# A change to a kernel

A Trainium2 kernel in Tile. Each change is traced through the code before it is run; then its result is given, and at the end why.

## The reference

~~~python
import math
import jax, jax.numpy as jnp
from jax import lax
import numpy as np
D_MODEL = 1024
BATCH = 1
SEQ = 512
DEPTH = 2
HEAD_DIM = 64
ROPE_THETA = 10000.0
BLOCK = 128
NORM_EPS = 1e-6
NEG_INF = -1e30
DA_HEADS = D_MODEL // (2 * HEAD_DIM)
DA_QK = DA_HEADS * 2 * HEAD_DIM
DA_V = DA_HEADS * 2 * HEAD_DIM
WINDOW = 128
SW_HEADS = D_MODEL // HEAD_DIM
SW_KV_HEADS = 4
SW_GROUP = SW_HEADS // SW_KV_HEADS
FFN_HIDDEN = ((8 * D_MODEL // 3 + 255) // 256) * 256
N_A = DEPTH // 2
N_B = DEPTH - N_A
kernel_name = 'yoco_diffattn_swa_sink_hybrid'
def rms_norm(x, g):
    xf = x.astype(jnp.float32)
    y = xf * lax.rsqrt(jnp.mean(xf * xf, axis=-1, keepdims=True) + NORM_EPS)
    return (y * g.astype(jnp.float32)).astype(x.dtype)
def rope_tables(positions):
    inv = 1.0 / (ROPE_THETA ** (jnp.arange(0, HEAD_DIM, 2, dtype=jnp.float32) / HEAD_DIM))
    ang = positions.astype(jnp.float32)[..., None] * inv
    return jnp.cos(ang), jnp.sin(ang)
def apply_rope(x, cos, sin):
    extra = x.ndim - 3
    shp = cos.shape[:2] + (1,) * extra + cos.shape[-1:]
    c = cos.reshape(shp)
    s = sin.reshape(shp)
    x1, x2 = jnp.split(x.astype(jnp.float32), 2, axis=-1)
    return jnp.concatenate([x1 * c - x2 * s, x2 * c + x1 * s], axis=-1).astype(x.dtype)
def swiglu(h, w_gate_up, w_down):
    g, u = jnp.split(h @ w_gate_up, 2, axis=-1)
    return (jax.nn.silu(g) * u) @ w_down
def diff_attention(h, cos, sin, w_qkv, q_norm, k_norm, lam_p, subln, w_o, layer_idx):
    B, S, _ = h.shape
    lambda_init = 0.8 - 0.6 * math.exp(-0.3 * layer_idx)
    q, k, v = jnp.split(h @ w_qkv, [DA_QK, 2 * DA_QK], axis=-1)
    q = apply_rope(rms_norm(q.reshape(B, S, DA_HEADS, 2, HEAD_DIM), q_norm), cos, sin)
    k = apply_rope(rms_norm(k.reshape(B, S, DA_HEADS, 2, HEAD_DIM), k_norm), cos, sin)
    v = v.reshape(B, S, DA_HEADS, 2 * HEAD_DIM)
    lp = lam_p.astype(jnp.float32)
    lam = jnp.exp(jnp.sum(lp[0] * lp[1])) - jnp.exp(jnp.sum(lp[2] * lp[3])) + lambda_init
    scale = 1.0 / math.sqrt(HEAD_DIM)
    nb = S // BLOCK
    qb = jnp.moveaxis(q.reshape(B, nb, BLOCK, DA_HEADS, 2, HEAD_DIM), 1, 0)
    kpos = jnp.arange(S)
    def one_block(args):
        qblk, i = args
        s = jnp.einsum('bqhcd,bkhcd->bhcqk', qblk, k).astype(jnp.float32) * scale
        qpos = i * BLOCK + jnp.arange(BLOCK)
        causal = kpos[None, :] <= qpos[:, None]
        p = jax.nn.softmax(jnp.where(causal, s, NEG_INF), axis=-1)
        a = p[:, :, 0] - lam * p[:, :, 1]
        return jnp.einsum('bhqk,bkhe->bqhe', a.astype(v.dtype), v)
    o = lax.map(one_block, (qb, jnp.arange(nb)))
    o = jnp.moveaxis(o, 0, 1).reshape(B, S, DA_HEADS, 2 * HEAD_DIM)
    o = rms_norm(o, subln) * (1.0 - lambda_init)
    return o.reshape(B, S, DA_V) @ w_o
def shared_kv(x, cos, sin, kv_norm, w_kv, k_norm):
    B, S, _ = x.shape
    k, v = jnp.split(rms_norm(x, kv_norm) @ w_kv, 2, axis=-1)
    k = apply_rope(rms_norm(k.reshape(B, S, SW_KV_HEADS, HEAD_DIM), k_norm), cos, sin)
    v = v.reshape(B, S, SW_KV_HEADS, HEAD_DIM)
    nb = S // WINDOW
    def band(t):
        tp = jnp.pad(t, ((0, 0), (WINDOW, 0), (0, 0), (0, 0))).reshape(B, nb + 1, WINDOW, SW_KV_HEADS, HEAD_DIM)
        return jnp.concatenate([tp[:, :-1], tp[:, 1:]], axis=2)
    return band(k), band(v)
def swa_sink_attention(h, cos, sin, w_q, q_norm, sinks, w_o, kw, vw):
    B, S, _ = h.shape
    nb = S // WINDOW
    q = (h @ w_q).reshape(B, S, SW_KV_HEADS, SW_GROUP, HEAD_DIM)
    q = apply_rope(rms_norm(q, q_norm), cos, sin)
    qb = q.reshape(B, nb, WINDOW, SW_KV_HEADS, SW_GROUP, HEAD_DIM)
    s = jnp.einsum('bnqhgd,bnkhd->bnhgqk', qb, kw).astype(jnp.float32) * (1.0 / math.sqrt(HEAD_DIM))
    qi = jnp.arange(WINDOW)[:, None]
    kj = jnp.arange(2 * WINDOW)[None, :]
    in_band = (kj > qi) & (kj <= qi + WINDOW)
    valid = in_band[None] & ((jnp.arange(nb)[:, None, None] > 0) | (kj >= WINDOW)[None])
    s = jnp.where(valid[None, :, None, None], s, NEG_INF)
    sink = sinks.astype(jnp.float32).reshape(SW_KV_HEADS, SW_GROUP)[None, None, :, :, None, None]
    m = jnp.maximum(jnp.max(s, axis=-1, keepdims=True), sink)
    e = jnp.exp(s - m)
    p = e / (jnp.sum(e, axis=-1, keepdims=True) + jnp.exp(sink - m))
    o = jnp.einsum('bnhgqk,bnkhd->bnqhgd', p.astype(vw.dtype), vw)
    return o.reshape(B, S, SW_HEADS * HEAD_DIM) @ w_o
def setup_inputs(seed: int = 0) -> dict:
    key = jax.random.key(seed)
    ks = jax.random.split(key, 24)
    f32 = jnp.float32
    def w(k, shape, fan_in):
        return jax.random.normal(k, shape, f32) * (fan_in ** -0.5)
    def gain(k, shape):
        return 1.0 + 0.02 * jax.random.normal(k, shape, f32)
    x = jax.random.normal(ks[0], (BATCH, SEQ, D_MODEL), f32)
    offset = jax.random.randint(ks[1], (BATCH, 1), 0, 4096, dtype=jnp.int32)
    positions = jnp.arange(SEQ, dtype=jnp.int32)[None, :] + offset
    return {
        'x': x,
        'positions': positions,
        'attn_norm': gain(ks[2], (DEPTH, D_MODEL)),
        'ffn_norm': gain(ks[3], (DEPTH, D_MODEL)),
        'w_gate_up': w(ks[4], (DEPTH, D_MODEL, 2 * FFN_HIDDEN), D_MODEL),
        'w_down': w(ks[5], (DEPTH, FFN_HIDDEN, D_MODEL), FFN_HIDDEN),
        'da_w_qkv': w(ks[6], (N_A, D_MODEL, 2 * DA_QK + DA_V), D_MODEL),
        'da_q_norm': gain(ks[7], (N_A, 2, HEAD_DIM)),
        'da_k_norm': gain(ks[8], (N_A, 2, HEAD_DIM)),
        'da_lambda': 0.1 * jax.random.normal(ks[9], (N_A, 4, HEAD_DIM), f32),
        'da_subln': gain(ks[10], (N_A, 2 * HEAD_DIM)),
        'da_w_o': w(ks[11], (N_A, DA_V, D_MODEL), DA_V),
        'kv_norm': gain(ks[12], (D_MODEL,)),
        'w_kv': w(ks[13], (D_MODEL, 2 * SW_KV_HEADS * HEAD_DIM), D_MODEL),
        'k_norm': gain(ks[14], (HEAD_DIM,)),
        'sw_w_q': w(ks[15], (N_B, D_MODEL, SW_HEADS * HEAD_DIM), D_MODEL),
        'sw_q_norm': gain(ks[16], (N_B, HEAD_DIM)),
        'sw_sinks': 0.5 * jax.random.normal(ks[17], (N_B, SW_HEADS), f32),
        'sw_w_o': w(ks[18], (N_B, SW_HEADS * HEAD_DIM, D_MODEL), SW_HEADS * HEAD_DIM),
    }
def reference(x, positions, attn_norm, ffn_norm, w_gate_up, w_down, da_w_qkv, da_q_norm, da_k_norm,
              da_lambda, da_subln, da_w_o, kv_norm, w_kv, k_norm, sw_w_q, sw_q_norm, sw_sinks, sw_w_o):
    cos, sin = rope_tables(positions)
    kw = vw = None
    for l in range(DEPTH):
        h = rms_norm(x, attn_norm[l])
        if l < N_A:
            x = x + diff_attention(h, cos, sin, da_w_qkv[l], da_q_norm[l], da_k_norm[l],
                                   da_lambda[l], da_subln[l], da_w_o[l], l)
        else:
            if l == N_A:
                kw, vw = shared_kv(x, cos, sin, kv_norm, w_kv, k_norm)
                h = rms_norm(x, attn_norm[l])
            j = l - N_A
            x = x + swa_sink_attention(h, cos, sin, sw_w_q[j], sw_q_norm[j], sw_sinks[j], sw_w_o[j], kw, vw)
        x = x + swiglu(rms_norm(x, ffn_norm[l]), w_gate_up[l], w_down[l])
    return x
_drawn_inputs = setup_inputs
def setup_inputs(seed=0):
    import zlib
    import numpy as np
    out = dict(_drawn_inputs(seed))
    spreads = {}
    factors = {'ffn_norm': 3.415,
     'da_q_norm': 3.642,
     'da_k_norm': 3.502,
     'da_lambda': 3.51,
     'da_subln': 3.241,
     'kv_norm': 8.0,
     'k_norm': 8.0,
     'sw_q_norm': 8.0,
     'sw_sinks': 56.484}
    for name, (base, spread) in spreads.items():
        noise = np.random.default_rng([zlib.crc32(name.encode()), seed]).standard_normal(out[name].shape)
        drawn = base * np.exp(spread * noise) if base else spread * noise
        out[name] = __import__('jax').numpy.asarray(drawn.astype(out[name].dtype))
    for name, factor in factors.items():
        out[name] = (out[name] * factor).astype(out[name].dtype)
    return out
~~~

## The kernel

This version passes the check below. Parts that the changes do not touch are left out, as marked.

~~~python
import math
from contextlib import ExitStack
import concourse.bass as bass
import concourse.tile as tile
from concourse import mybir
from concourse.masks import make_identity
from concourse._compat import with_exitstack
F32 = mybir.dt.float32
F32R = mybir.dt.float32r
I32 = mybir.dt.int32
AF = mybir.ActivationFunctionType
ALU = mybir.AluOpType
AX = mybir.AxisListType
PSUM = bass.MemoryType.PSUM
P = 128
S = 512
NT = S // P
D = 1024
KT = D // P
HD = 64
FFN = 2816
NQ = FFN // 256
EPS = 1e-6
# ... lines 24 to 66 stand in the diff
        (41.8, U, 3, 0),
# ... lines 68 to 112 stand in the diff
def two_pi_parts():
    rest, parts = 2.0 * math.pi, []
    for _ in range(5):
        e = math.floor(math.log2(rest))
        step = 2.0 ** (e - 7)
        part = math.floor(rest / step) * step
        parts.append(part)
        rest -= part
    parts.append(rest)
    return parts
# ... lines 123 to 147 left out
):
    nc = tc.nc
    count = [0]
    def nm(s):
        count[0] += 1
        return f"{s}_{count[0]}"
    cp = ctx.enter_context(tc.tile_pool(name="cp", bufs=1))
    xp = ctx.enter_context(tc.tile_pool(name="xp", bufs=1))
    wp = ctx.enter_context(tc.tile_pool(name="wp", bufs=1))
# ... lines 157 to 160 left out
    pri = {"boost": BOOST, "evac": EVAC}
    def acc():
        return ps.tile([P, 512], F32, name=nm("acc"), tag="acc", bufs=4)
    def att(tag="tr"):
        return ps.tile([P, 512], F32, name=nm(tag), tag=tag, bufs=3 if tag == "tr" else 1)
    def small(shape, tag, bufs=2, dt=F32):
        return sp.tile(shape, dt, name=nm(tag), tag=tag, bufs=bufs)
# ... lines 168 to 196 left out
        with tc.high_priority(offset=2 * HOT):
# ... lines 198 to 223 left out
    def parts(unit, raw, h, gains=None, by_cols=False):
        a, b = raw.shape[1:]
        part = raw[:, :, h * b // 2:(h + 1) * b // 2] if by_cols else raw[:, h * a // 2:(h + 1) * a // 2, :]
        hi = wp.tile(list(part.shape), F32R, name=nm("hi"), tag="hi", bufs=HLB)
        lo = wp.tile(list(part.shape), F32R, name=nm("lo"), tag="lo", bufs=HLB)
# ... lines 229 to 240 left out
        with tc.high_priority(offset=pri["boost"]):
# ... lines 242 to 249 left out
        nc.tensor.matmul(dst, sh, mh, start=start, stop=False)
        nc.tensor.matmul(dst, sh, ml, start=False, stop=False)
        nc.tensor.matmul(dst, sl, mh, start=False, stop=stop)
    def split_evac(hi, lo, src):
        with tc.high_priority(offset=pri["evac"]):
            nc.scalar.copy(hi, src)
            nc.vector.tensor_tensor(lo, src, hi.bitcast(F32), op=ALU.subtract)
    def new_hT():
        hh = xp.tile([P, KT, S], F32R, name=nm("hTh"), tag="hTh", bufs=1)
        hl = xp.tile([P, KT, S], F32R, name=nm("hTl"), tag="hTl", bufs=1)
        return hh, hl
    def transpose_in(hT, src, t, h):
        pt = att()
# ... lines 263 to 267 left out
    def gemm(units_fn, hT, width, per_unit, post, hook=None):
        units = units_fn()
        pts = [acc() for _ in range(NT)]
# ... lines 271 to 303 left out
        for _ in gen:
# ... lines 305 to 316 left out
        ts = []
# ... lines 318 to 323 left out
    def head_stats(ap, ts, groups):
# ... lines 325 to 333 left out
        scl = small([P, 32], "hscl", bufs=2)[:, 0:n]
# ... lines 335 to 338 left out
    def rope(ap, t, groups, turns, stretch, nk, kscl, twice=True):
        w = groups * HD
        u = ap.tile([P, 512], F32, name=nm("u"), tag="u", bufs=3)[:, 0:w]
        td = ap.tile([P, 512], F32, name=nm("td"), tag="td", bufs=TDB)[:, 0:w]
# ... lines 343 to 345 left out
        out, src, by = stretch(td)
        nc.vector.tensor_tensor(out, src, by, op=ALU.mult)
        nc.vector.tensor_tensor(td, td, u, op=ALU.add)
        q, k = td[:, 0:w - nk * HD], td[:, w - nk * HD:w]
        if nk and not twice:
            k3 = k.rearrange("p (g e) -> p g e", e=HD)
            nc.vector.tensor_tensor(k3, k3, kscl.unsqueeze(2).to_broadcast([P, nk, HD]), op=ALU.mult)
            return td
        if nk:
            kd = ap.tile([P, 512], F32, name=nm("kd"), tag="kd", bufs=1)
            k2 = kd.rearrange("p (g a e) -> p g a e", a=2, e=HD)
            nc.vector.tensor_tensor(k2[:, :, 0, :], k.rearrange("p (g e) -> p g e", e=HD),
                                    kscl.unsqueeze(2).to_broadcast([P, nk, HD]), op=ALU.mult)
            nc.scalar.copy(k2[:, :, 1, :], k2[:, :, 0, :])
            k = kd
        return q, k
    def turn_cols(z, n):
        pt = att()
        for g in range(n):
# ... lines 365 to 379 stand in the diff
        src = pt.rearrange("p (g q) -> p g q", q=P)
        hi, lo = (z[:, :, t * P:(t + 1) * P] for z in kT)
        with tc.high_priority(offset=pri["evac"]):
            nc.scalar.copy(hi, src)
            nc.vector.tensor_tensor(lo, src, hi.bitcast(F32), op=ALU.subtract)
# ... lines 385 to 388 left out
    def o_block(units, pieces, t, ready=None):
        while ready and not ready():
            yield None
        for n in range(2):
            pt = acc()
# ... lines 394 to 400 left out
    class Flow:
# ... lines 402 to 405 left out
        def prep(self, ring, fn, after=-1):
            order = self.rings[ring]
            held = order[-self.size[ring]] if len(order) >= self.size[ring] else None
            order.append(len(self.preps))
            self.preps.append((fn, held, after))
            self.last.append(None)
            return ring, len(order) - 1
        def step(self, fn, *uses):
            for ring, k in uses:
                self.last[self.rings[ring][k]] = len(self.steps)
            self.steps.append((fn, uses))
            return len(self.steps) - 1
# ... lines 418 to 431 left out
    class Ffn:
# ... lines 433 to 443 left out
        def norm(self, t):
            if self.hT is None:
                self.hT = new_hT()
            with tc.high_priority(offset=HOT):
# ... lines 448 to 453 left out
                for h in range(2):
                    hs = slice(h * 512, (h + 1) * 512)
# ... lines 456 to 464 left out
        def up_tile(self, pt, unit, col, c0, c1):
            hT = self.hT
            for k in range(KT):
                hi, lo = unit[k // 4].halves[col]
                mm3(pt[:, c0:c1], hi[:, k % 4, :], lo[:, k % 4, :],
                    hT[0][:, k, c0:c1], hT[1][:, k, c0:c1], k == 0, k == KT - 1)
        def gate(self, dst, pg, pu):
            with tc.high_priority(offset=HOT):
                nc.scalar.activation(dst, pg, AF.Silu)
                nc.vector.tensor_tensor(dst, dst, pu, op=ALU.mult)
        def new_lf(self, q):
            self.lf[q] = self.fp.tile([P, 7, 256], F32, name=nm("lf"), tag="lf", bufs=3)
            return self.lf[q]
        def left(self, q):
            z = self.lf[q]
            tt = nc.vector.tensor_tensor
            tt(z[:, 4, :], z[:, 1, :], z[:, 3, :], op=ALU.add)
            tt(z[:, 5, :], z[:, 4, :], z[:, 0, :], op=ALU.subtract)
# ... lines 483 to 503 stand in the diff
            pts = self.pts = [acc() for _ in range(4)]
            for c0 in (0, 256):
                for m in range(4):
                    if c0 == 0 and m in lead:
                        lead[m]()
# ... lines 509 to 546 stand in the diff
                            self.load_g(q)
                return go
            def part(m, c, j):
                def go():
                    if j == 0:
                        banks.append(acc())
                    hi, lo = parts[m, c, j]
                    for k in range(4):
                        z = 4 * j + k
                        mm3(banks[-1], hi[:, k, :], lo[:, k, :], self.hT[0][:, z, :], self.hT[1][:, z, :],
                            z == 0, z == KT - 1)
                    if c and j:
                        lf = self.new_lf(q) if m == 0 else self.lf[q]
                        self.gate(lf[:, 2 * m:2 * m + 2].rearrange("p a q -> p (a q)"), *banks[-2:])
                        if m:
                            self.left(q)
                return go
# ... lines 564 to 568 left out
        def up7(self, flow, q):
            parts, st, bank = {}, {}, {}
            tt = nc.vector.tensor_tensor
            def sums12():
                r0, r1 = self.rs[q, 0], self.rs[q, 1]
                for n in range(2):
                    st[n] = wp.tile([P, 2, 4, P], F32, name=nm("raw"), tag="raw", bufs=RAWB)
                tt(st[0], r0[:, :, :, P:256], r1[:, :, :, P:256], op=ALU.add)
                tt(st[1], st[0], r0[:, :, :, 0:P], op=ALU.subtract)
            def source(f, c):
                if f in ("s1", "s2", "s4"):
                    return st[f == "s2"][:, c]
                return self.rs[q, f in ("12", "22")][:, c, :, P:256] if f in ("s3", "22") else \
# ... lines 582 to 588 stand in the diff
                    if (f, c) == ("s1", 1):
                        tt(r0[:, :, :, P:256], r0[:, :, :, 0:P], r0[:, :, :, P:256], op=ALU.subtract)
                    if (f, c) == ("s2", 1):
                        tt(st[0], r1[:, :, :, 0:P], st[1], op=ALU.subtract)
                    if (f, c) == ("s3", 1):
                        self.load_r(q + 1, 1)
                    if (f, c) == ("22", 1):
                        self.load_r(q + 2, 0)
                        self.load_g(q)
                return go
            def product(f, c, b, n, fresh):
                def go():
                    if fresh:
                        bank[b, c] = acc() if b == "X" else att("po") if (b, c) == ("Z", 1) else att()
                    hi, lo = parts[f, c]
                    bh, bl = self.block(n)
                    dst = bank[b, c][:, 0:256]
# ... lines 606 to 614 left out
                    with tc.high_priority(offset=HOT):
# ... lines 616 to 631 left out
                        if f == "s4":
                            d = uc[:, 1, :] if c else lf[:, 1, :]
                            tt(d, d, y, op=ALU.add)
                            if c:
                                tt(lf[:, 1:4:2, :], lf[:, 1:4:2, :], uc[:, 1:3, :], op=ALU.mult)
                            else:
                                nc.scalar.activation(lf[:, 1:4:2, :], lf[:, 1:4:2, :], AF.Silu)
                        if f == "22":
                            if c:
                                tt(lf[:, 2, :], lf[:, 2, :], x, op=ALU.mult)
                            else:
                                nc.scalar.activation(lf[:, 2, :], x, AF.Silu)
                    if (f, c) == ("22", 1):
                        self.left(q)
                return go
# ... lines 647 to 653 stand in the diff
            banks, rights, lefts = {}, {}, {}
            tt = nc.vector.tensor_tensor
# ... lines 656 to 668 stand in the diff
                    src = self.lf[q][:, (0, 2, 5, 4, 1, 6, 3)[s], :]
                    ah = self.fp.tile([P, 256], F32R, name=nm("ah"), tag="ah", bufs=AHB)
                    al = self.fp.tile([P, 256], F32R, name=nm("al"), tag="al", bufs=AHB)
                    nc.scalar.copy(ah, src)
                    tt(al, src, ah.bitcast(F32), op=ALU.subtract)
                    lefts[s, q] = ah, al
                return go
            def part(s, b, t, i, fresh, post):
                def go():
                    if fresh and i == 0:
                        if last:
                            banks[b, t] = att() if b == "Z" else acc()
                        else:
                            banks[b, t] = acc() if b == "Y" else att("po") if (b, t) == ("Z", 1) else att()
                    if i == 0 and hook.get(s) and t in hook[s]:
                        hook[s][t]()
                    bank, tk = banks[b, t], slice(t * P, (t + 1) * P)
                    (ah, al), (hi, lo) = lefts[s, qs[i]], rights[s, qs[i]]
                    for n, (l, r) in enumerate(((ah, hi), (ah, lo), (al, hi))):
                        nc.tensor.matmul(bank, l[:, tk], r, start=fresh and i == 0 and n == 0,
                                         stop=i == len(qs) - 1 and n == 2, skip_group_check=not fresh)
                    if i < len(qs) - 1:
                        return
                    for a, n, end in post:
                        tok = 2 * a + t
                        pieces = 2 if last == "out" and end and tok == 3 else 1
                        w = 512 // pieces
                        for c0 in range(0, 512, w):
                            cs = slice(n * 512 + c0, n * 512 + c0 + w)
                            with tc.high_priority(offset=HOT):
                                if last or not XDB:
                                    tt(xs[:, tok, cs], xs[:, tok, cs], bank[:, c0:c0 + w], op=ALU.add)
                                else:
                                    xd = self.fp.tile([P, 512], F32, name=nm("xd"), tag="xd", bufs=XDB)
                                    nc.scalar.copy(xd, bank)
                                    nc.gpsimd.dma_start(out=xs[:, tok, cs], in_=xd, accum_op=ALU.add)
# ... lines 705 to 710 stand in the diff
                ("X", False, ((0, 0, False),)),
                ("Y", True, ((1, 0, False),)),
                ("X", False, ((1, 0, True),)),
# ... lines 714 to 732 stand in the diff
            chunks = [(0, 1), (2, 3, 4), (5, 6, 7), (8, 9, 10)]
            for qs in chunks:
# ... lines 735 to 740 stand in the diff
        def first_pair(self):
            self.load_g(0)
            lf = self.new_lf(0)
            for m in range(2):
                self.gate(lf[:, 2 * m:2 * m + 2].rearrange("p a q -> p (a q)"), self.pts[2 * m], self.pts[2 * m + 1])
            self.left(0)
    hT = new_hT()
    def first_turn(k):
        if k >= KT:
            return
        pt = att()
        for t in range(NT):
            nc.tensor.transpose(pt[:, t * P:(t + 1) * P], xs[:, t, k * P:(k + 1) * P], ident)
        gk = gT[:, k:k + 1]
        with tc.high_priority(offset=HOT):
# ... lines 756 to 762 left out
    maskD = cp.tile([P, 512], F32, name="maskD")
# ... lines 764 to 826 left out
    class Pair:
# ... lines 828 to 858 left out
        def rope(self, i):
            if i >= NT:
                return
            t = self.ts[i]
# ... lines 863 to 866 left out
                return [(u[:, j, a], z[:, j, b], s[:, j, b].unsqueeze(1).to_broadcast([P, 2, 2, 32])) for j in range(2)]
            def stretch(td):
                td, z = (y.rearrange("p (j h e) -> p j h e", j=2, h=2) for y in (td, t))
                return td, z, Cd[:, i].unsqueeze(2).to_broadcast([P, 2, 2, P])
            self.td[i] = rope(self.ap, t, 8, turns, stretch, 4, self.scl[:, i, 4:8], False)
# ... lines 872 to 896 stand in the diff
            mx, sm, sb = self.mx, self.sm, self.sb[i]
            nc.vector.scalar_tensor_tensor(mx, mx, -1.0, self.scl[:, i, 0:4], op0=ALU.mult, op1=ALU.mult)
            for h in range(2):
                for c in range(2):
                    g = 2 * h + c
                    nc.scalar.activation(sb[h][:, c, 0:n], sb[h][:, c, 0:n], AF.Exp, bias=mx[:, g:g + 1],
                                         scale=self.scl[:, i, g:g + 1], accum_out=sm[:, g:g + 1])
            rs = small([P, 2], "rs2")
            nc.vector.reciprocal(rs, sm[:, 1::2])
            cl = small([P, 2], "cl")
            nc.vector.scalar_tensor_tensor(cl, rs, nlam, sm[:, 0::2], op0=ALU.mult, op1=ALU.mult)
            for h in range(2):
                p0, p1 = sb[h][:, 0, 0:n], sb[h][:, 1, 0:n]
# ... lines 910 to 915 left out
        def turn(self, i, h):
# ... lines 917 to 920 left out
            th, tl = self.aT[hf, h]
            pt = att()
            src = self.sb[i][h]
# ... lines 924 to 930 left out
        def weigh(self, hf, h):
# ... lines 932 to 934 left out
            th, tl = self.aT[hf, h]
# ... lines 936 to 972 left out
    with tc.tile_pool(name="da", bufs=1, reuse_waits="tile") as ap:
# ... lines 974 to 1028 left out
        def o_da(half, ts, ready=None):
# ... lines 1030 to 1034 left out
        at = [0]
        for p in range(4):
            pr = pairs[p]
            todo = sorted(late + [(z[0], 1) + z[1:] for z in pr.steps()], key=lambda z: z[:2])
            if p < 3:
# ... lines 1040 to 1042 left out
                todo = [z for z in todo if z[0] < 48]
# ... lines 1044 to 1059 left out
        for n, _ in enumerate(o_da(1, (3,))):
# ... lines 1061 to 1064 left out
    with tc.tile_pool(name="ffn0", bufs=1, reuse_waits="tile") as fp:
# ... lines 1066 to 1074 left out
            lead(1)()
        ffn.rest(fp, {6: {0: lead(2), 1: lead(3)}, "end": tail}, lambda t, ns: None)
    hT = nxt[0]
    pri.update(boost=SW_BOOST, evac=SW_EVAC)
    with tc.tile_pool(name="sw", bufs=1, reuse_waits="tile") as ap:
        gq = [gT[:, 8 + k:9 + k] for k in range(KT)]
# ... lines 1081 to 1092 stand in the diff
            nc.gpsimd.dma_start(out=gsw[:, 1, :], in_=k_norm.partition_broadcast(P))
            nc.gpsimd.affine_select(out=maskS[:, 0:P], in_=maskS[:, 0:P], pattern=[[1, P]],
                                    compare_op=ALU.is_gt, fill=NEG, base=0, channel_multiplier=-1)
            for e in range(2):
                nc.gpsimd.memset(vpad[e][:, :, 0::2, :].bitcast(F32), 0.0)
            tables(Cs, Ss, gsw, HD, nc.gpsimd, nc.gpsimd)
        def units_of(wv, c0, width, gains):
            step = 1024 // width
            def go():
                return [load_w([wv[:, k:k + step, c0:c0 + width]], step, width, gains[k:k + step]) for k in range(0, KT, step)]
            return go
        def heads(z):
            return z.rearrange("p (g e) -> p g e", e=HD)
# ... lines 1106 to 1113 left out
        def sw_rope(t, i, j, groups, kscl):
            C = Cs[:, i, j, :].unsqueeze(1).to_broadcast([P, groups, HD])
# ... lines 1116 to 1119 left out
        def k_post(pts):
            tk = []
            for t in range(NT):
                tt = ap.tile([P, 256], F32, name=nm("tk"), tag="tk", bufs=4)
# ... lines 1124 to 1126 left out
            ks = head_stats(ap, tk, 4)
            for t in range(NT):
                td["k", t] = sw_rope(tk[t], t, 1, 4, ks[:, t, :])[1]
        def v_post(pts):
            for t in range(NT):
                src = heads(pts[t][:, 0:256])
                dh = vpad[0][:, t, 1::2, :]
                with tc.high_priority(offset=HOT):
                    nc.scalar.activation(dh, src, AF.Copy, scale=rx[:, t:t + 1])
                    nc.vector.scalar_tensor_tensor(vpad[1][:, t, 1::2, :], src, rx[:, t:t + 1], dh.bitcast(F32),
                                                   op0=ALU.mult, op1=ALU.subtract)
            vdone.add(0)
        def place(u):
            ch, r = divmod(u, 8)
            i, kk = divmod(r, 2)
            return ch, i, kk, 2 * ch + kk, ((i - 1, i) if i else (0,))
# ... lines 1143 to 1173 stand in the diff
            nc.vector.scalar_tensor_tensor(mx, mx, -1.0, qscl, op0=ALU.mult, op1=ALU.mult)
            nc.vector.scalar_tensor_tensor(mx, sk, -1.0, mx, op0=ALU.mult, op1=ALU.min)
            es = small([P, 4], "es")
            nc.vector.tensor_tensor(es, sk, mx, op=ALU.add)
            for g in range(4):
                nc.scalar.activation(sb[:, g, 0:n], sb[:, g, 0:n], AF.Exp, bias=mx[:, g:g + 1], scale=qscl[:, g:g + 1],
                                     accum_out=sm[:, g:g + 1])
            nc.scalar.activation(es, es, AF.Exp)
            nc.vector.tensor_tensor(sm, sm, es, op=ALU.add)
            rs = small([P, 4], "rs")
            nc.vector.reciprocal(rs, sm)
            for g in range(4):
                nc.scalar.activation(sb[:, g, 0:n], sb[:, g, 0:n], AF.Copy, scale=rs[:, g:g + 1])
            soft[u] = sb
        pT, soft, kdone, vdone = {}, {}, set(), set()
        def turn_p(u, b):
            ch, i, kk, kv, blocks = place(u)
            if b >= len(blocks):
                return
            pt = att()
# ... lines 1194 to 1200 left out
        def weigh(u):
            ch, i, kk, kv, blocks = place(u)
# ... lines 1203 to 1227 left out
        def hook(k, t):
# ... lines 1229 to 1235 left out
            if k == 2:
                transpose_in(hT, xs[:, 1, :], 1, 1)
                transpose_in(hT, xs[:, 2, :], 2, 1)
            if k == 3:
                transpose_in(hT, xs[:, 3, :], 3, 1)
        run(gemm(units_of(wkv, 0, 256, gkv), hT, 256, 4, k_post, hook))
        def turn_k(t):
            k_evac(kT, t, turn_cols(td["k", t], 4))
            kdone.add(t)
        def hook(k, j):
            if j:
                return
            for t, at in enumerate(SW_K):
                if at == k:
                    turn_k(t)
# ... lines 1251 to 1258 stand in the diff
                     gemm(units_of(wqv, 512, 512, gq), hT, 512, 2, q_post(1))]
                    + [o_sw(0, t) for t in range(NT)] + [o_sw(1, t) for t in range(NT - 1)])
        now = 0.0
        for at, *z in sorted(todo, key=lambda z: z[0]):
            fill.pull(at - now)
            now = at
# ... lines 1265 to 1273 left out
        for n, _ in enumerate(o_sw(1, 3)):
# ... lines 1275 to 1279 left out
    with tc.tile_pool(name="ffn1", bufs=1, reuse_waits="tile") as fp:
# ... lines 1281 to 1290 left out
def kernel(**inputs):
# ... lines 1292 to 1298 left out
    for name in _INS + ['inv_freq']:
        a = _np.ascontiguousarray(inputs[name] if name in inputs else _inv_freq())
        arrays[f"in_{name}_dram"] = a
        args.append(nc.dram_tensor(f"in_{name}_dram", a.shape, _mybir.dt.from_np(a.dtype), kind="ExternalInput").ap())
    for i, (shape, dtype) in enumerate(_OUTS):
        dt = _mybir.dt.from_np(_np.dtype(dtype))
        args.append(nc.dram_tensor(f"out_{i}_dram", shape, dt, kind="ExternalOutput").ap())
# ... lines 1306 to 1309 left out
~~~

## The check

Each version is built for the chip and then run in the instruction-level simulator with its race detector on. The run must end, and the outputs must be finite and agree with the reference within bounds. A version can fail by a data race, a semaphore race, a deadlock, NaN or inf, wrong values, a read of memory that it has not written, or a refusal by the build. The simulator fills memory that was never written with NaN and refuses most reads of bytes that still belong to an earlier tile. Tile gives a tile its slot at its first write; tiles of one tag take their slots in the order in which the code first writes them, while other ready work may be reordered; a deadlock over slots is found when the kernel is built. The race detector takes semaphore waits and drains, with what follows from them, as order. Queue order serves between TensorE's matmuls and transposes, except in the row-tile case below; on another engine it does not order a compute instruction's write after an earlier compute instruction's read, whatever the distance. It also counts as data races, when nothing orders them, two engines on one PSUM bank and 32-partition quadrant, reads included; two matmuls from different row tiles of one tiling mode into one bank and quadrant; and two Pool instructions in which different Q7 cores both read or both write the same 16 partitions, the cores being counted from each operand's start partition. A wait on an engine's compute instruction covers its earlier compute instructions. Most reads of SBUF or PSUM bytes last written under another tensor's name are refused, padding included.

## Change 1, to the kernel above

~~~diff
--- before.py
+++ after.py
@@ -24,43 +24,46 @@
 NEG = -1e30
 SCALE = 0.125
 LAM0 = 0.8 - 0.6 * math.exp(-0.3 * 0)
-FAST = (2, 3, 5, 6, 8, 9)
-AHEAD = {'w': 4, 'a': 4}
-AHB = 5
+FAST = (2, 3, 4, 5, 6, 7, 8, 9, 10)
+AHEAD = {'w': 6, 'a': 5}
+AHB = 6
 WRAW = 3
 XDB = 0
-BOOST = 42
+DLO = (1, 5)
+LATE = 2
+GS = 5
+NTH = 4
+FIRST = lambda nc: nc.sync
+BOOST = 18
 HOT = 1220
-EVAC = 17
+EVAC = 3
 RAWB = 2
 HLB = 8
 TDB = 2
 QB = 3
 AFTER_A = 2
 AFTER_V = 2
-NPRI = 759
-DA_FILL = 0.65
+NPRI = 184
+DA_FILL = 0.6339
 def DA_STEPS(T, C, U, W, N, B):
     return [
-        (0, T, 0),
-        (5, C, 0, 0),
+        (1.3, T, 0),
         (5.4, T, 1),
-        (5.78, C, 0, 1),
-        (7.16, C, 1, 0),
-        (11, C, 1, 1),
+        (6.4, C, 0, (0, 1)),
+        (9.7, C, 1, (0, 1)),
         (11.9, T, 2),
         (13.5, U, 0, 1),
-        (17.5, U, 0, 0),
-        (17.8, C, 2, 0),
+        (16, U, 0, 0),
+        (17.8, C, 2, (0,)),
         (19, T, 3),
-        (20.59, U, 1, 0),
-        (20.84, C, 2, 1),
-        (22.01, W, 0, 0),
+        (20.6, U, 1, 0),
+        (20.8, C, 2, (1,)),
+        (22, W, 0, 0),
         (23.1, U, 1, 1),
-        (24.5, C, 3, 0),
+        (24.5, C, 3, (0,)),
         (28.5, W, 0, 1),
         (30.5, N, 0),
-        (31.9, C, 3, 1),
+        (31.9, C, 3, (1,)),
         (32.5, U, 2, 0),
         (38.3, B, 0),
         (38.8, U, 2, 1),
@@ -68,45 +71,43 @@
         (42.8, U, 3, 1),
         (43, W, 1, 0),
         (43.1, W, 1, 1),
-        (47.84, N, 1),
-        (58.9, B, 1),
+        (47.8, N, 1),
+        (59.2, B, 1),
     ]
 def DA_STEPS3(T, C, U, W, N, B):
     return [
         (0, T, 0),
-        (3, C, 0, 0),
+        (3, C, 0, (0, 1)),
         (5, T, 1),
-        (6, C, 0, 1),
-        (10, C, 1, 0),
-        (12.5, C, 1, 1),
+        (9.1, C, 1, (0, 1)),
         (13, T, 2),
         (13.5, U, 0, 0),
         (15, U, 0, 1),
-        (16.2, C, 2, 0),
+        (16.2, C, 2, (0,)),
         (19, T, 3),
-        (20.3, C, 2, 1),
+        (19.7, U, 1, 0),
         (22.4, U, 1, 1),
-        (23.5, U, 1, 0),
-        (25, C, 3, 0),
+        (24.4, C, 2, (1,)),
+        (25.2, C, 3, (0,)),
         (26.3, W, 0, 0),
         (27.3, W, 0, 1),
         (30.9, N, 0),
-        (31.4, C, 3, 1),
+        (31.4, C, 3, (1,)),
         (35.8, U, 2, 1),
-        (36.16, B, 0),
+        (36.2, B, 0),
         (37.1, U, 2, 0),
         (39.4, U, 3, 0),
         (40.8, U, 3, 1),
         (42.8, W, 1, 0),
-        (43.34, W, 1, 1),
-        (48.57, N, 1),
-        (56.87, B, 1),
+        (43.3, W, 1, 1),
+        (48.6, N, 1),
+        (56.9, B, 1),
     ]
 DA_FILL3 = 0.4757
 SW_K = [4, 5, 6, 12]
-SW_AT = [5.2, 7.3, 8.7, 15.1, 16, 17.8, 8.8, 10.9, 12.3, 18.7, 19.6, 21.3, 10.1, 13.3, 14.8, 21.1, 22, 23.7, 14.7, 16.8, 18.3, 24.6, 25.5, 27.73, 16.7, 19.5, 20.9, 27.3, 28.2, 29.9, 21.66, 23.76, 25.16, 31.56, 32.46, 34.96, 26.5, 28.6, 30, 36.4, 37.3, 39, 31.1, 33.2, 34.6, 41, 41.9, 43.6, 37.3, 39.4, 40.8, 45.7, 48.1, 49.8, 39, 41.1, 42.5, 48.24, 49.8, 51.5, 43.1, 45.2, 46.6, 53.13, 53.9, 55.6, 45.6, 47.7, 49.1, 56.3, 56.83, 58.1, 49.9, 52, 53.4, 60.6, 61.36, 61.69, 52.53, 55.4, 56.8, 64, 64.1, 65.09, 57.5, 59.6, 61, 67.86, 68.3, 70.39, 61.5, 63.6, 65, 72.2, 72.3, 74.39]
-SW_R = [-0.4, 13.7, 14.24, 39.07, 43.47, 47.06]
-SW_F = 37.2
+SW_AT = [3.6, 8, 13.5, 14.4, 16.2, 6.5, 10, 16.4, 17.3, 19, 7.8, 12.2, 18.8, 19.7, 21.4, 12.4, 16, 22.3, 22.3, 25.4, 16.1, 20, 26.7, 27.6, 29.3, 21.1, 24.3, 31, 31.9, 34.4, 26.5, 29.7, 36.4, 36.4, 39, 31.1, 34.3, 41, 41, 43.6, 37.3, 40.8, 44.7, 46.3, 49.8, 39, 42.5, 47.2, 48, 51.5, 43.1, 46.6, 52.1, 53.9, 55.6, 43.7, 49.7, 55.3, 56.8, 58.1, 49.9, 53.4, 59.6, 60.2, 61.7, 50.9, 55.2, 62.2, 62.5, 63.4, 55.9, 59.4, 65.2, 66.7, 68.7, 58.4, 63.4, 69.5, 70.7, 72.7]
+SW_R = [-0.4, 13.7, 16.5, 39.1, 43.5, 47.1]
+SW_F = 34
 SW_BOOST = 43
 SW_EVAC = 50
 OSW = 8
@@ -365,15 +366,14 @@
             nc.tensor.transpose(pt[:, g * P:(g + 1) * P], z[:, g * P:(g + 1) * P], ident)
         return pt
     def q_evac(ap, pt):
-        q = ap.tile([P, 512], F32R, name=nm("q"), tag="q", bufs=QB)
-        src = pt[:, 0:256].rearrange("p (s q) -> p s q", q=P)
-        dst = q.rearrange("p (s j q) -> p s j q", j=2, q=P)
-        a, b = slice(0, HD), slice(HD, P)
-        with tc.high_priority(offset=pri["evac"]):
-            for j, (own, other) in enumerate(((a, b), (b, a))):
-                nc.scalar.copy(dst[own, :, j], src[own])
-                nc.vector.tensor_tensor(dst[other, :, j], src[own], dst[own, :, j].bitcast(F32), op=ALU.subtract)
+        q = [ap.tile([P, 256], F32R, name=nm("q"), tag=f"q{z}", bufs=QB) for z in "hl"]
+        split_evac(*q, pt[:, 0:256])
         return q
+    def half_rows(banks, cols, q, k):
+        for a, b in ((0, 0), (0, 1), (1, 0)):
+            for c in range(2):
+                rows = slice(c * HD, (c + 1) * HD)
+                nc.tensor.matmul(banks[c][:, cols], q[a][rows], k[b][rows], start=a + b == 0, stop=a == 1)
     def new_kT(ap, tag):
         return [ap.tile([P, 4, S], F32R, name=nm(tag), tag=f"{tag}{z}") for z in "hl"]
     def k_evac(kT, t, pt):
@@ -483,21 +483,25 @@
             tt(z[:, 1, :], z[:, 0, :], z[:, 1, :], op=ALU.subtract)
             tt(z[:, 6, :], z[:, 2, :], z[:, 5, :], op=ALU.subtract)
         def load_g(self, q):
-            g = self.gs[q] = self.fp.tile([P, 5, 512], F32, name=nm("g"), tag="g", bufs=3)
+            g = self.gs[q] = self.fp.tile([P, GS, 512], F32, name=nm("g"), tag="g", bufs=3)
             for r in range(2):
                 w = self.wd[:, 2 * q + r, :]
                 nc.sync.dma_start(out=g[:, r, :], in_=w[:, 512:1024])
                 nc.sync.dma_start(out=g[:, 2 + r, :], in_=w[:, 0:512])
-        def load_r(self, q, j):
+        def load_r(self, q, j, queue=nc.sync):
             if q < NQ:
                 r = self.rs[q, j] = self.fp.tile([P, 2, 4, 256], F32, name=nm("r"), tag="r", bufs=WRAW)
                 for c in range(2):
-                    nc.sync.dma_start(out=r[:, c], in_=self.wu[:, 4 * j:4 * j + 4, c * FFN + q * 256:c * FFN + (q + 1) * 256])
-        def split(self, src, shape):
+                    queue.dma_start(out=r[:, c], in_=self.wu[:, 4 * j:4 * j + 4, c * FFN + q * 256:c * FFN + (q + 1) * 256])
+        def split(self, src, shape, move=False):
             hi = wp.tile(shape, F32R, name=nm("hi"), tag="hi", bufs=HLB)
             lo = wp.tile(shape, F32R, name=nm("lo"), tag="lo", bufs=HLB)
+            if move:
+                nc.scalar.activation(lo, src, AF.Copy, scale=-1.0)
+                nc.gpsimd.dma_start(out=lo.bitcast(F32), in_=src, accum_op=ALU.add)
             nc.scalar.copy(hi, src)
-            nc.vector.tensor_tensor(lo, src, hi.bitcast(F32), op=ALU.subtract)
+            if not move:
+                nc.vector.tensor_tensor(lo, src, hi.bitcast(F32), op=ALU.subtract)
             return hi, lo
         def start(self, lead):
             gu = self.load_up(0)
@@ -509,38 +513,43 @@
                     self.up_tile(pts[m], gu[m % 2], m // 2, c0, c0 + 256)
         def tokens(self):
             fp, (hh, hl) = self.fp, self.hT
-            self.th, self.tl = (fp.tile([P, 4, 4, 256], F32R, name=nm(z), tag=z) for z in ("th", "tl"))
-            ra, rb = (fp.tile([P, 10, 256], F32, name=nm("g"), tag="g", bufs=3) for _ in range(2))
+            ra, rb = (fp.tile([P, 2 * GS, 256], F32, name=nm("g"), tag="g", bufs=3) for _ in range(2))
             b11, b12, b21, b22 = ra[:, 0:4], ra[:, 4:8], rb[:, 0:4], rb[:, 4:8]
             tt = nc.vector.tensor_tensor
             def whole(dst, k, t):
                 sl = (slice(None), slice(k, k + 4), slice(t, t + 256))
                 tt(dst, hh[sl].bitcast(F32), hl[sl].bitcast(F32), op=ALU.add)
             def put(n, src):
-                nc.scalar.copy(self.th[:, n], src)
-                tt(self.tl[:, n], src, self.th[:, n].bitcast(F32), op=ALU.subtract)
-            whole(b11, 0, 0)
-            whole(b12, 0, 256)
-            whole(b22, 4, 256)
-            whole(b21, 4, 0)
-            tt(b22, b22, b12, op=ALU.subtract)
-            tt(b12, b12, b11, op=ALU.subtract)
-            tt(b11, b22, b11, op=ALU.add)
-            put(0, b12)
-            put(1, b11)
-            tt(b21, b21, b11, op=ALU.subtract)
-            put(2, b22)
-            put(3, b21)
+                h, l = self.block(n)
+                nc.scalar.copy(h, src)
+                tt(l, src, h.bitcast(F32), op=ALU.subtract)
+            def sums():
+                tt(b22, b22, b12, op=ALU.subtract)
+                tt(b12, b12, b11, op=ALU.subtract)
+            def sums2():
+                tt(b11, b22, b11, op=ALU.add)
+                tt(b21, b21, b11, op=ALU.subtract)
+            self.later = lambda: put(6, b22)
+            yield whole(b11, 0, 0), whole(b12, 0, 256)
+            yield whole(b22, 4, 256), whole(b21, 4, 0)
+            yield sums()
+            yield put(3, b12), sums2()
+            yield put(4, b11)
+            yield put(5, b21)
+            if NTH == 4:
+                yield self.later()
         def block(self, n):
             if n < 3:
                 k, t = ((0, 0), (4, 0), (4, 256))[n]
                 return [z[:, k:k + 4, t:t + 256] for z in self.hT]
+            if n - 3 == NTH:
+                return [z[:, 0:4, 256:512] for z in self.hT]
             return self.th[:, n - 3], self.tl[:, n - 3]
         def up(self, flow, q):
             parts, banks = {}, []
             def make(m, c, j):
                 def go():
-                    parts[m, c, j] = self.split(self.rs[q, j][:, c, :, m * P:(m + 1) * P], [P, 4, P])
+                    parts[m, c, j] = self.split(self.rs[q, j][:, c, :, m * P:(m + 1) * P], [P, 4, P], (m, c, j) in DLO)
                     if m and c:
                         self.load_r(q + 1 + j, 1 - j)
                         if j:
@@ -582,7 +591,7 @@
                     self.rs[q, f == "12"][:, c, :, 0:P]
             def make(f, c):
                 def go():
-                    parts[f, c] = self.split(source(f, c), [P, 4, P])
+                    parts[f, c] = self.split(source(f, c), [P, 4, P], (f, c) in DLO)
                     r0, r1 = self.rs[q, 0], self.rs[q, 1]
                     if (f, c) == ("11", 1):
                         sums12()
@@ -647,7 +656,7 @@
             for f, c in (("11", 0), ("11", 1), ("s1", 0), ("s1", 1), ("s2", 0), ("s2", 1), ("12", 0), ("s3", 0),
                          ("s3", 1), ("12", 1), ("s4", 0), ("s4", 1), ("22", 0), ("22", 1)):
                 b, n, fresh = {"11": ("X", 0, True), "s1": ("Y", 3, True), "s2": ("X", 4, False), "12": ("Z", 1, True),
-                               "s3": ("X", 5, False), "s4": ("Y", 2, False), "22": ("X", 6, False)}[f]
+                               "s3": ("X", 6, False), "s4": ("Y", 2, False), "22": ("X", 5, False)}[f]
                 last = flow.step(product(f, c, b, n, fresh), flow.prep("w", make(f, c)))
             self.ready[q] = last
         def down(self, flow, qs, last, hook, done):
@@ -656,13 +665,16 @@
             def make_right(s, q):
                 def go():
                     g = self.gs[q]
-                    rights[s, q] = [z[:, 0, :] for z in self.split(g[:, (0, 1, 4, 0, 2, 3, 1)[s]:][:, 0:1, :], [P, 1, 512])]
-                    if s == 0:
-                        tt(g[:, 0, :], g[:, 2, :], g[:, 0, :], op=ALU.subtract)
-                        tt(g[:, 4, :], g[:, 3, :], g[:, 0, :], op=ALU.subtract)
+                    two = GS - 1 if GS == 6 else 0
+                    if s == 2:
+                        tt(g[:, two, :], g[:, 3, :], g[:, 4, :], op=ALU.subtract)
+                    src = (0, 1, two, 4, 2, 3, two)[s]
+                    rights[s, q] = [z[:, 0, :] for z in self.split(g[:, src:src + 1, :], [P, 1, 512], s in DLO)]
+                    if s == 1:
+                        tt(g[:, 4, :], g[:, 2, :], g[:, 0, :], op=ALU.subtract)
                         tt(g[:, 2, :], g[:, 3, :], g[:, 2, :], op=ALU.subtract)
-                    if s == 1:
-                        tt(g[:, 1, :], g[:, 1, :], g[:, 4, :], op=ALU.subtract)
+                    if s == 2:
+                        tt(g[:, two, :], g[:, 1, :], g[:, two, :], op=ALU.subtract)
                 return go
             def make_left(s, q):
                 def go():
@@ -705,6 +717,7 @@
                             if end and last:
                                 done(tok, cs)
                 return go
+            todo = []
             for s, (b, fresh, post) in enumerate((
                 ("X", True, ((0, 1, False),)),
                 ("Z", True, ((0, 1, True),)),
@@ -714,19 +727,29 @@
                 ("Y", False, ((0, 0, True),)),
                 ("X", False, ((1, 1, True),)),
             )):
-                uses = [(flow.prep("w", make_right(s, q)), flow.prep("a", make_left(s, q), self.ready[q])) for q in qs]
+                todo.append((s, b, fresh, post))
+            heads, n = LATE, len(qs) - 1
+            if heads == 3:
+                todo[2:4] = todo[3], todo[2]
+            order = [(z, i) for z in todo[:heads] for i in range(n)] + [(z, n) for z in todo[:heads]] +                 [(z, i) for z in todo[heads:] for i in range(n + 1)]
+            for (s, b, fresh, post), i in order:
+                q = qs[i]
+                uses = flow.prep("w", make_right(s, q)), flow.prep("a", make_left(s, q), self.ready[q])
                 for t in range(2):
-                    for i in range(len(qs)):
-                        flow.step(part(s, b, t, i, fresh, post), *uses[i])
+                    flow.step(part(s, b, t, i, fresh, post), *uses)
             if "end" in hook:
                 flow.step(hook["end"])
         def rest(self, fp, hook, done, out=False):
             self.fp = fp
             self.lf, self.gs, self.rs, self.ready = {}, {}, {}, {0: -1}
+            self.th, self.tl = (fp.tile([P, NTH, 4, 256], F32R, name=nm(z), tag=z) for z in ("th", "tl"))
+            for z in ("ah", "al"):
+                fp.tile([P, 256], F32R, name=nm(z), tag=z, bufs=AHB)
             for q, j in ((1, 0), (1, 1), (2, 0)):
-                self.load_r(q, j)
+                self.load_r(q, j, FIRST(nc))
             if FAST:
-                self.tokens()
+                for _ in self.tokens():
+                    pass
             flow = Flow({"w": HLB, "a": AHB})
             flow.step(lambda: self.first_pair())
             self.ready[0] = 0
@@ -735,6 +758,8 @@
                 for q in qs:
                     if q:
                         (self.up7 if q in FAST else self.up)(flow, q)
+                        if q == 1 and NTH == 3:
+                            flow.step(lambda: self.later())
                 end = qs is chunks[-1]
                 self.down(flow, qs, end and ("out" if out else "mid"), hook if end else {}, done)
             flow.run()
@@ -872,25 +897,24 @@
         def flip(self, i):
             k_evac(self.qkT, i, turn_cols(self.td[i], 4))
             self.rope(i + 1)
-        def score(self, i, h):
+        def score(self, i, hs):
             n = (i + 1) * P
-            if h == 0:
+            if hs[0] == 0:
                 self.mx = small([P, 4], "mx")
                 self.sm = small([P, 4], "sm")
                 self.sb[i] = [self.ap.tile([P, 2, 512], F32, name=nm("s"), tag="s", bufs=4) for _ in range(2)]
             pts = [att() for _ in range(2)]
             tk = slice(i * P, (i + 1) * P)
-            for a, b in ((0, 0), (0, 1), (1, 0)):
+            cols = [slice(x * 256, x * 256 + n) for x in range(len(hs))]
+            for x, h in enumerate(hs):
+                half_rows(pts, cols[x], [z[:, h, tk] for z in self.qkT], [z[:, 2 + h, 0:n] for z in self.qkT])
+            for x, h in enumerate(hs):
                 for c in range(2):
-                    rows = slice(c * HD, (c + 1) * HD)
-                    nc.tensor.matmul(pts[c][:, 0:n], self.qkT[a][rows, h, tk], self.qkT[b][rows, 2 + h, 0:n],
-                                     start=a + b == 0, stop=a == 1)
-            for c in range(2):
-                with tc.high_priority(offset=pri["evac"]):
-                    nc.vector.tensor_tensor_reduce(
-                        out=self.sb[i][h][:, c, 0:n], in0=pts[c][:, 0:n], in1=maskD[:, 512 - n:512], scale=1.0,
-                        scalar=-3e38, op0=ALU.add, op1=ALU.max, accum_out=self.mx[:, 2 * h + c:2 * h + c + 1])
-            if h == 1:
+                    with tc.high_priority(offset=pri["evac"]):
+                        nc.vector.tensor_tensor_reduce(
+                            out=self.sb[i][h][:, c, 0:n], in0=pts[c][:, cols[x]], in1=maskD[:, 512 - n:512], scale=1.0,
+                            scalar=-3e38, op0=ALU.add, op1=ALU.max, accum_out=self.mx[:, 2 * h + c:2 * h + c + 1])
+            if hs[-1] == 1:
                 self.soften(i)
         def soften(self, i):
             n = (i + 1) * P
@@ -1081,12 +1105,14 @@
         gkv = [gT[:, 16 + k:17 + k] for k in range(KT)]
         Cs = ap.tile([P, NT, 2, HD], F32, name="Cs")
         Ss = ap.tile([P, NT, 2, HD], F32, name="Ss")
+        ap.tile([P, D], F32, name="s", tag="s", bufs=4)
+        ap.tile([P, 512], F32, name="t", tag="t", bufs=4)
         maskS = maskD[:, 256:512]
         vpad = [ap.tile([P, NT, 9, HD], F32R, name=nm("vpad"), tag=f"vpad{e}") for e in range(2)]
         kT = new_kT(ap, "kTs")
         wqv = sw_w_q[0].rearrange("(k p) n -> p k n", p=P)
         wkv = w_kv.rearrange("(k p) n -> p k n", p=P)
-        ts, scl, td, qs, sbs, o_all = {}, {}, {}, {}, {}, {}
+        ts, scl, td, qs, o_all = {}, {}, {}, {}, {}
         def prepare():
             gsw = ap.tile([P, 2, HD], F32, name="gsw", tag="tk", bufs=4)
             nc.gpsimd.dma_start(out=gsw[:, 0, :], in_=sw_q_norm[0].partition_broadcast(P))
@@ -1143,31 +1169,23 @@
         def turn_q(u):
             ch, i, kk, kv, blocks = place(u)
             qs[u] = q_evac(ap, turn_cols(td[ch, i][:, kk * 256:(kk + 1) * 256], 2))
-        def score(u, pr):
+        def score(u):
             ch, i, kk, kv, blocks = place(u)
             assert kdone.issuperset(blocks)
             n = len(blocks) * P
-            if pr == 0:
-                sbs[u] = ap.tile([P, 4, 256], F32, name=nm("s"), tag="s", bufs=4), small([P, 4], "mx")
-            sb, mx = sbs[u]
-            q = qs[u]
-            pt = att()
-            for e in range(2):
-                g = 2 * pr + e
-                cs = slice(e * 256, e * 256 + n)
-                gsl = slice(g * P, (g + 1) * P)
-                ks = slice(blocks[0] * P, blocks[0] * P + n)
-                nc.tensor.matmul(pt[:, cs], q[:, gsl], kT[0][:, kv, ks], start=True, stop=False)
-                nc.tensor.matmul(pt[:, cs], q[:, gsl], kT[1][:, kv, ks], start=False, stop=True)
-            for e in range(2):
-                g = 2 * pr + e
-                cs = slice(e * 256, e * 256 + n)
-                with tc.high_priority(offset=pri["evac"]):
-                    nc.vector.tensor_tensor_reduce(
-                        out=sb[:, g, 0:n], in0=pt[:, cs], in1=maskS[:, 256 - n:256], scale=1.0, scalar=-3e38,
-                        op0=ALU.add, op1=ALU.max, accum_out=mx[:, g:g + 1])
-            if pr == 0:
-                return
+            sb, mx = ap.tile([P, 4, 256], F32, name=nm("s"), tag="s", bufs=4), small([P, 4], "mx")
+            pts = [att() for _ in range(2)]
+            ks = slice(blocks[0] * P, blocks[0] * P + n)
+            cols = [slice(s * 256, s * 256 + n) for s in range(2)]
+            for s in range(2):
+                half_rows(pts, cols[s], [z[:, s * P:(s + 1) * P] for z in qs[u]], [z[:, kv, ks] for z in kT])
+            for s in range(2):
+                for c in range(2):
+                    g = 2 * s + c
+                    with tc.high_priority(offset=pri["evac"]):
+                        nc.vector.tensor_tensor_reduce(
+                            out=sb[:, g, 0:n], in0=pts[c][:, cols[s]], in1=maskS[:, 256 - n:256], scale=1.0, scalar=-3e38,
+                            op0=ALU.add, op1=ALU.max, accum_out=mx[:, g:g + 1])
             sm = small([P, 4], "sm")
             sk = sinkb[:, 4 * kv:4 * kv + 4]
             qscl = scl[ch][:, i, 4 * kk:4 * kk + 4]
@@ -1251,8 +1269,8 @@
         run(gemm(units_of(wqv, 0, 512, gq), hT, 512, 2, q_post(0), hook))
         todo = [(k - 8, t, turn_k) for t, k in enumerate(SW_K) if k >= 8]
         for u in range(16):
-            for n, f in enumerate((turn_q, score, score, turn_p, turn_p, weigh)):
-                todo.append((SW_AT[6 * u + n], u, f) + ((n - 1,) if n in (1, 2) else (n - 3,) if n in (3, 4) else ()))
+            for n, f in enumerate((turn_q, score, turn_p, turn_p, weigh)):
+                todo.append((SW_AT[5 * u + n], u, f) + ((n - 2,) if n in (2, 3) else ()))
         todo += [(at, *z, q_rope) for at, z in zip(SW_R, ((0, 1), (0, 2), (0, 3), (1, 1), (1, 2), (1, 3)))]
         todo.append((SW_F, Ffn))
         fill = Fill([gemm(units_of(wkv, 256, 256, gkv), hT, 256, 4, v_post),
~~~

### Trace

**Step 1. The hunks, in order.**
- Constants: `FAST` covers q=2..10, `AHB` is 6, and new `DLO`, `LATE`, `GS`, `NTH`, `FIRST`; priorities and step tables change. The C steps carry a tuple of heads. `SW_AT` has five times per u.
- `q_evac`: two F32R tiles [P,256], tags `qh`/`ql`. New `half_rows`: K=64 matmuls, one bank per row half.
- `load_g`, `load_r`: same shapes with GS=5; a queue argument.
- `split`: a `move` path, ScalarE plus an accumulating DMA.
- `tokens`, `block`: a generator; `th`/`tl` come from `rest`.
- `up7`: s3 takes block 6, 22 takes block 5.
- `make_right`: new slots for the weight sums.
- `down`: new step order. `rest`: unwritten `ah`/`al` tiles.
- `Pair.score`: one or two heads per call.
- sw: unwritten `s` and `t` tiles; `score(u)` uses two banks.

**Step 2. Row tiles in `half_rows`.** Does a bank receive matmuls from two row tiles? `nc.tensor.matmul(banks[c][:, cols], q[a][rows], k[b][rows], ...)` has rows 0..63 for c=0 and 64..127 for c=1, and `banks[c]` is a separate `att()` tile. So pts[0] gets only the upper tile and pts[1] only the lower. A slot reused with the other row half is released only after its VectorE reads, which follow the earlier matmuls.

**Step 3. Two groups in one bank.** For x=0 and x=1 the columns are 0..n and 256..256+n. The second `start` clears bits over the whole 2 KiB bank, as the Trainium skill's PSUM page states, but not data. The first group's six matmuls (three per bank) were all issued before it, so nothing accumulates there again. Two heads are passed only for i=0 (n=128) and i=1 (n=256), ending at column 512. i=2 and i=3 pass one head, n=384 and 512. All fit.

**Step 4. Meaning of the sw score.** Are the key rows present in both halves? `rope` with `twice` writes `k2[:, :, 0, :]` and copies to `k2[:, :, 1, :]`, so after the transpose both 64-row halves of `kT[:, kv]` hold head kv. Query block s, half c is head 2s+c, matching `g = 2 * s + c`. The products hi·hi, hi·lo and lo·hi are summed; lo·lo is dropped, which is tiny.

**Step 5. Slots in sw.** `qh`/`ql` have 3 slots: turn_q for u=3 at 12.4 follows score 0 at 8; u=4 at 16.1 follows score 1 at 10; u=11 at 43.7 follows score 8 at 40.8; u=15 at 58.4 follows score 12 at 53.4. `s` has 4: score 4 at 20 follows turn_p of u=0 at 13.5; score 9 at 42.5 follows u=5 at 31.9. `td` has 2: rope (0,3) at 16.5 follows turn_q of u=2, 3 at 7.8 and 12.4; rope (1,3) at 47.1 follows u=10, 11 at 43.1 and 43.7. Each turn_q also follows its rope: u=4 16.1 against 13.7, u=14 55.9 against 47.1. No cycle. The weigh of u=0 moves to 16.2 and depends on `v_post` through `Fill`, whose lines are left out.

**Step 6. Slots in DA.** sb[2][0] at 17.8 follows both turns of block 0 (13.5, 16). sb[3][0] at 24.5 follows turns of block 1 (20.6, 23.1). In `DA_STEPS3`, 16.2 follows 13.5 and 15; 25.2 follows 19.7 and 22.4. `self.mx` is renewed only when `hs[0] == 0`, and C 2 (1,) at 24.4 precedes C 3 (0,) at 25.2, so no maximum is mixed.

**Step 7. Token blocks.** With b22:=b22−b12 and b12:=b12−b11, `sums2` gives b11:=b22+b11 and b21:=b21−b11. put(3)=b12, put(4)=b11, put(5)=b21, put(6)=b22. Formerly s3 read the b22 difference through 5 and 22 read b21 through 6; now s3 reads 6 and 22 reads 5. The swap matches. With NTH=4, `n - 3 == NTH` is false for 6, so th[3] is read, and `if NTH == 4: yield self.later()` writes it. The `for _ in self.tokens()` loop drains the generator before any product.

**Step 8. Weight sums.** Does slot reuse break a value? s=0 reads g0; s=1 reads g1, then g4:=g2−g0, g2:=g3−g2. s=2: g0:=g3−g4 = g3−g2+g0 (the originals), read, then g0:=g1−g0. s=3 reads g4, s=4 g2, s=5 g3, s=6 g0. The old sequence used exactly these seven values. They require s=0, 1, 2.. per q; in `order` for q's 2,3,4 it runs (s0,2),(s0,3),(s1,2),(s1,3),(s0,4),(s1,4), then s2 for all. Each q stays in order.

**Step 9. The accumulation order in `down`.** X and Z groups are open together, in separate tiles. X0, X1, Z0 take three `tr` slots and Z1 `po`; Y takes `acc`. For the last chunk X and Y fill four `acc`. These are the same simultaneous counts as before. The start is at i=0 and the stop at i=len−1, still first and last within each group. Later X steps have `start=False`, with no other start in that bank, so they add. In ffn0, lead(3) at s=6 now precedes token 2's last post; the lines of `lead` are left out.

**Step 10. `split` with `move`.** `DLO=(1,5)` holds integers, so tuple tests in `up` and `up7` are false; only `s in DLO` is true. lo := −round(src), then the DMA adds src, giving src−hi. The Trainium skill's DMA page requires accumulation from GpSimd and that earlier accesses of those bytes be waited for; it is issued there, both sides F32, and Tile sees ACT's write, the DMA's write and the matmul's read of one tile. The source g1 or g3 is not rewritten by the following sums: s=1 writes only g4 and g2. lo is left unrounded as F32 bits read as F32R; whether the builder objects is not printed.

**Step 11. Rings.** `load_r`: q=1 loads (2,1),(3,0); q=2 loads (3,1),(4,0); q=10 loads nothing. The slot of r[2,0] is free once s3's second split is done, where (3,1) is requested. g3 waits for g0, whose last split (s6,q0) precedes up7(3) in ring order.

**Step 12. Unwritten tiles and space.** The `s`, `t`, `ah`, `al` placeholders are never written, so they take no slot. `AHB` adds 2 KiB; the q tags keep 6 KiB. The total cannot be formed.

**Step 13. Weighing.** No fault follows from the printed lines. The riskiest new access is the accumulating DMA into `lo`, closed by `accum_op=ALU.add` on `nc.gpsimd` within one tracked tile. Residual doubt lies in hidden `Fill` and `lead` lines and in slot order under the new priorities. The forecast is a pass.

Verdict before the run: it passes the check (chance of passing: 77 in 100).

### Result

The version passed the check.

## Why change 1 passed

A near version gave wrong values:

~~~text
output 0 (1, 512, 1024): relative error 1.045e+00 (under 2e-2 is asked for); farthest at (0, 13, 536): 52.7627067565918 for -33.76451873779297
~~~

From that version to this one:

~~~diff
--- before.py
+++ after.py
@@ -30,6 +30,6 @@
 WRAW = 3
 XDB = 0
-DLO = (1, 4, 5)
-LATE = 5
+DLO = (1, 5)
+LATE = 2
 GS = 5
 NTH = 4
@@ -730,4 +730,6 @@
                 todo.append((s, b, fresh, post))
             heads, n = LATE, len(qs) - 1
+            if heads == 3:
+                todo[2:4] = todo[3], todo[2]
             order = [(z, i) for z in todo[:heads] for i in range(n)] + [(z, n) for z in todo[:heads]] +                 [(z, i) for z in todo[heads:] for i in range(n + 1)]
             for (s, b, fresh, post), i in order:
~~~

The easy place to break is the new step order in `down`. Bank X is a running sum that is read part-way: s=0, 2, 4 and 6 all add into it, and each step's `post` adds its present content to `xs` once `i == len(qs) - 1`. A read is right only if every earlier X step, and no later one, is in the bank.

With `LATE = 2` the hoisted steps are s=0 (X) and s=1 (Z). For q's 2, 3, 4 the order is s0 on 2, 3; s1 on 2, 3; s0 on 4; s1 on 4; then s2. X is read after s0 before s2 touches it.

The near version has `LATE = 5`, which hoists s0 to s4. For chunk (0, 1), q0's s2 and s4 products are already in X when s0's post reads it at q1. The s0 post is `(0, 1, False)`, so columns 512 and up of tokens 0 to 255 get extra products. The message's finite error of 1.045 with its farthest point at (13, 536) fits that. `DLO` also differs, but s=4's source `g[:, 2]` is not rewritten after s=1, so it is likely innocent; alone it was not run. The `heads == 3` swap is inert at 2. The rule comes from the code.

On a chip. No chip run of this version is shown, and a pass in the simulator leaves that open.

The trace in hindsight. The forecast was right. Step 9 came nearest: `start` at i=0, later X steps adding, and banks in separate tiles all hold, but they hold in the near version too. It did not ask when each `post` reads X between steps, which is the risk that the near version hit; step 8 printed the very order (s0 and s1 on q 2, 3, then on 4, then s2) that closes it. 

The pass settles step 10's doubt over unrounded `lo` bits for this build and simulator, and step 13's over slot order. Steps 5 and 9 rested on left-out lines of `Fill` and `lead`, step 4 on those of `sw_rope`.

To carry over. Where steps that share a PSUM bank are reordered and the bank is read between them as a running sum, list for every read which products are already in it, and let no later step's product be issued before that read.
